# A change to a kernel

A Trainium2 kernel in raw Bass. Each change is traced through the code before it is run; then its result is given, and at the end why.

## The inputs

From the reference program:

~~~python
D_MODEL = 1024
BATCH = 1
SEQ = 512
DEPTH = 1
RWKV_HEADS = 8
RWKV_HEAD_DIM = 64
RWKV_DIM = RWKV_HEADS * RWKV_HEAD_DIM
RWKV_W_LORA = 64
RWKV_A_LORA = 64
RWKV_G_LORA = 128
RWKV_GN_EPS = 64e-5
MLA_HEADS = 8
MLA_Q_LORA = 256
MLA_KV_LORA = 128
MLA_NOPE_DIM = 64
MLA_ROPE_DIM = 32
MLA_V_DIM = 64
MLA_DIM = MLA_HEADS * MLA_V_DIM
ROPE_BASE = 10000.0
DIFF_HEADS = 4
DIFF_QK_DIM = 64
DIFF_V_DIM = 2 * DIFF_QK_DIM
DIFF_DIM = DIFF_HEADS * DIFF_V_DIM
REL_BUCKETS = 32
REL_MAX_DISTANCE = 128
D_FF = 2816
CONV_WIDTH = 3
N_BRANCHES = 3
Q_BLOCK = 128
NORM_EPS = 1e-6
RWKV_COLS = 3 * RWKV_DIM + RWKV_W_LORA + RWKV_A_LORA + RWKV_G_LORA
MLA_COLS = MLA_Q_LORA + MLA_KV_LORA + MLA_ROPE_DIM
DIFF_COLS = 2 * (DIFF_HEADS * 2 * DIFF_QK_DIM) + DIFF_DIM
GATE_COLS = N_BRANCHES * D_MODEL
IN_COLS = RWKV_COLS + MLA_COLS + DIFF_COLS + GATE_COLS
IN_SPLITS = (RWKV_COLS, RWKV_COLS + MLA_COLS, RWKV_COLS + MLA_COLS + DIFF_COLS)
DEPTH_2 = 2
HEAD_DIM = 64
NSA_HEADS = 8
def setup_inputs(seed=0):
    out = dict(first_inputs(seed))
    for name, value in second_inputs(seed + 1).items():
        if name != "x":
            out[name + "_2"] = value
    return out
def setup_inputs(seed=0):
    import zlib
    import numpy as np
    out = dict(_drawn_inputs(seed))
    spreads = {}
    factors = {'b_gate': 2.701,
     'rwkv_w2': 42.75,
     'rwkv_a0': 5.14,
     'rwkv_k_k': 21.028,
     'rwkv_k_a': 3.632,
     'rwkv_ln_w': 15.892,
     'rwkv_ln_b': 42.897,
     'mla_q_norm': 8.0,
     'mla_kv_norm': 8.0,
     'diff_subln': 12.096,
     'ffn_conv_b': 12.802,
     'cmp_pe_2': 8.0,
     'gm_ln_g_2': 4.086,
     'gm_ln_b_2': 4.77,
     'gm_bs_2': 3.224,
     'norm_ffn': 5.568}
    for name, (base, spread) in spreads.items():
        noise = np.random.default_rng([zlib.crc32(name.encode()), seed]).standard_normal(out[name].shape)
        drawn = base * np.exp(spread * noise) if base else spread * noise
        out[name] = jnp.asarray(drawn.astype(out[name].dtype))
    for name, factor in factors.items():
        out[name] = (out[name] * factor).astype(out[name].dtype)
    return out
~~~

## The kernel

This version passes the check below. Parts that the changes do not touch are left out, as marked.

~~~python
import math
from contextlib import ExitStack
from itertools import chain
import numpy as np
import concourse.bass as bass
from concourse import mybir
F32 = mybir.dt.float32
F32R = mybir.dt.float32r
BF16 = mybir.dt.bfloat16
I32 = mybir.dt.int32
ALU = mybir.AluOpType
ACT = mybir.ActivationFunctionType
AX = mybir.AxisListType.X
MUL, ADD, SUB, MAX = ALU.mult, ALU.add, ALU.subtract, ALU.max
T = 512
# ... lines 16 to 18 left out
NST = 5
NWS = 3
HID = 11
def c128(start):
    return np.arange(start, start + 128)
# ... lines 24 to 60 left out
def offsets(sizes):
    at, off = 0, {}
# ... lines 63 to 77 left out
    def activation(self, *a, **kw):
        return lambda eng: eng.activation(*a, **kw)
    def tensor_tensor(self, *a, **kw):
        return lambda eng: eng.tensor_tensor(*a, **kw)
# ... lines 82 to 91 left out
    def tensor_copy(self, *a, **kw):
        return lambda eng: eng.tensor_copy(*a, **kw)
# ... lines 94 to 100 left out
class Prog:
    ENG = ("pe", "act", "dve", "pool", "sp")
    def __init__(self, nc, ctx):
        self.nc = nc
        self.q = {e: [] for e in self.ENG}
        self.sem = {e: ctx.enter_context(nc.semaphore("s_" + e)) for e in self.ENG}
        self.n = {e: 0 for e in self.ENG}
        self.seen = {e: {} for e in self.ENG}
# ... lines 109 to 114 left out
    def wait(self, e, toks):
        for tok in toks:
# ... lines 117 to 122 left out
            if self.seen[e].get(id(sem), 0) < v:
                self.seen[e][id(sem)] = v
                self.q[e].append(lambda eng, sem=sem, v=v: eng.wait_ge(sem, v))
    def emit(self, e, toks, fn, inc=True):
        self.wait(e, toks)
        fn = fn(QUEUED)
        if inc:
            self.n[e] += 1
            sem = self.sem[e]
            self.q[e].append(lambda eng: fn(eng).then_inc(sem, 1))
            return (sem, self.n[e])
        self.q[e].append(fn)
    def now(self, e):
        return (self.sem[e], self.n[e])
    def act(self, fn, *toks, alone=False):
        return self.emit("act", [None if alone else self.now("act"), *toks], fn)
    def dve(self, fn, *toks, alone=False):
        return self.emit("dve", [None if alone else self.now("dve"), *toks], fn)
# ... lines 141 to 144 left out
    def load(self, out, src, *toks, e="sp"):
        sem = self.semaphore(f"d{len(self.loads)}")
        self.wait(e, toks)
        self.q[e].append(lambda eng: eng.dma_start(out, src).then_inc(sem, 16))
        self.loads.append((sem, 16))
# ... lines 150 to 155 left out
    def bank(self):
        b = self.banks.pop(0)
        return Bank(self, b)
class Bank:
# ... lines 160 to 162 left out
    def mm(self, out, lhsT, rhs, start, stop, *toks, inc=False):
        toks = list(toks)
        if self.first:
            toks.append(self.k.bank_free[self.b])
            self.first = False
        return self.k.pe(lambda e: e.matmul(out, lhsT, rhs, start=start, stop=stop, skip_group_check=True), *toks, inc=inc)
    def tr(self, out, in_, ident, *toks, inc=False):
        toks = list(toks)
        if self.first:
            toks.append(self.k.bank_free[self.b])
            self.first = False
        return self.k.pe(lambda e: e.transpose(out, in_, ident), *toks, inc=inc)
    def free(self, *toks):
        self.k.bank_free[self.b] = list(toks)
        self.k.banks.append(self.b)
class Weights:
# ... lines 179 to 184 left out
        self.split = 0
# ... lines 186 to 189 left out
        self.ready = {}
        self.at = None
    def _is_raw(self, n):
        return self.plan[n] if self.plan is not None else self.raw[n]
    def _need(self, n):
        k = self.k
        total = len(self.plan) if self.plan is not None else n + 1
        while self.split < total:
# ... lines 198 to 211 left out
            else:
                self.nsplit += 1
                st, wh, wl = self.stage[m % NST], self.wh[w], self.wl[w]
# ... lines 215 to 221 left out
    def _load(self, n, sem, dst):
        self.k.q["sp"].append(lambda eng: eng.dma_start(dst, self.k.wdram[n]).then_inc(sem, 16))
# ... lines 224 to 237 left out
    def wide(self, spec, n512=True):
        assert len(self.specs) % 4 == 0
        name, idx, rows, cols = spec
# ... lines 241 to 247 left out
    def slab(self, name, idx, row, col):
        assert self.last()
        for j in range(8):
            _, tok = self.block((name, idx, c128(row), c128(col + 128 * j)), raw=True)
# ... lines 252 to 263 left out
class Arena:
    def __init__(self, base, at, cols):
        self.base, self.at, self.end = base, at, cols
    def t(self, cols):
        a = self.at
        self.at += cols
        assert self.at <= self.end, (self.at, self.end)
        return self.base[:, a:a + cols]
    def ts(self, n, cols):
        return [self.t(cols) for _ in range(n)]
def fe(spec_cols, name, idx, kt, mt_rows=None):
    return [(name, idx, c128(k * 128) if mt_rows is None else mt_rows[k * 128:(k + 1) * 128], spec_cols) for k in range(kt)]
class Net:
    def __init__(self, k, W, mem):
        self.k, self.W, self.m = k, W, mem
        self.kc, self.vec = mem["kc"], mem["vec"]
# ... lines 280 to 282 left out
        self.AH = [mem["AH"][:, t * T:(t + 1) * T] for t in range(12)]
        self.AL = [mem["AL"][:, t * T:(t + 1) * T] for t in range(12)]
    def C(self, name, a=0, b=None):
        at, n = self.m["koff"][name]
        return self.kc[:, at + a:at + (n if b is None else b)]
    def V(self, name, i):
        at, n = self.m["voff"][name]
        assert i < n
        return self.vec[:, at + i:at + i + 1]
    def linear(self, specs, hi, lo, ready):
        W, k = self.W, self.k
        b = k.bank()
        for i, s in enumerate(specs):
            wh, wl, tok = W.block(s)
            end = i == len(specs) - 1
            b.mm(b.ap, wh, hi[i], i == 0, False, tok, ready[i] if isinstance(ready, list) else ready)
            b.mm(b.ap, wh, lo[i], False, False)
            last = b.mm(b.ap, wl, hi[i], False, end, inc=end or W.last())
            if W.last():
                W.used(last)
        return b, last
# ... lines 304 to 307 left out
    def split(self, src, hi, lo, *toks):
        k = self.k
        a = k.act(lambda e: e.activation(hi, src, ACT.Copy), *toks, alone=True)
        return k.dve(lambda e: e.tensor_tensor(lo, src, hi.bitcast(F32), SUB), a, *toks, alone=True)
    def sums_start(self, tmp=None):
        self.ss = dict(b=self.k.bank(), tmp=tmp or self.m["nrm"][0:2], held=None, n=0, pe=[None, None])
    def _sums_mm(self, stop):
        s, k = self.ss, self.k
        sq, tok, i = s["held"]
        s["pe"][i % 2] = s["b"].mm(s["b"].ap, self.C("ones"), sq, i == 0, stop, tok, inc=True)
    def sums_add(self, x, tok):
# ... lines 319 to 321 left out
        sq = s["tmp"][i % 2]
# ... lines 323 to 338 left out
    def norm_split(self, src, gain, rs, tmp, hi, lo, tok, shift=None):
# ... lines 340 to 342 left out
        def rest(s, i, a):
# ... lines 344 to 364 left out
    def softmax_factor(self, st, tok, gate=None):
# ... lines 366 to 382 left out
    def turn(self, P, nk, PT, tok, pt_free, rows=128):
# ... lines 384 to 390 left out
    def ffn(self, up, down, act_tile, resid, ready, fill=iter(())):
        k, W = self.k, self.W
        for half in range(2):
            done_before = k.now("pe")
            ready2 = []
            for j in range(HID):
                g = half * HID + j
                bg, tg = self.linear(fe(c128(g * 128), *up, 8), self.HH, self.HL, ready)
# ... lines 399 to 413 left out
def rwkv(net, A, oR, ready):
    k, W, C, V = net.k, net.W, net.C, net.V
# ... lines 416 to 428 left out
    def stream(raw):
# ... lines 430 to 432 left out
        def act(fn, *toks):
            last["act"] = k.act(fn, own("act"), *toks, alone=True)
            return last["act"]
        def dve(fn, *toks):
            last["dve"] = k.dve(fn, own("dve"), *toks, alone=True)
            return last["dve"]
# ... lines 439 to 444 left out
        def mm(b, out, lhsT, rhs, *toks):
            last["pe"] = b.mm(out, lhsT, rhs, True, True, *toks, inc=True)
            return last["pe"]
        def pairs(b, lhsT, rhs, *toks, rhs_fixed=None):
            for c in range(NC):
                cc = slice(64 * c, 64 * c + 64)
                for p in range(2):
                    rows = slice(64 * p, 64 * p + 64)
# ... lines 453 to 473 left out
        def part(hp, hs, rkv, tiles, S, U, tS):
# ... lines 475 to 505 left out
            dve(lambda e: e.tensor_scalar(s["sq"], s["sq"], 1e-12, None, MAX), a)
# ... lines 507 to 519 left out
            tb = dve(lambda e: e.scalar_tensor_tensor(s["sq"], rt, V("r_k", hp), s["kn"], MUL, MUL))
# ... lines 521 to 602 left out
            for c in range(NC):
                cc = slice(64 * c, 64 * c + 64)
                b = k.bank()
                for p in range(2):
                    rows = slice(64 * p, 64 * p + 64)
                    t1 = b.mm(b.ap[rows, 0:64], s["W1T"][rows, cc], S[rows, :], True, True, a, tS, inc=p == 1)
# ... lines 609 to 612 left out
                both = [slice(64 * p, 64 * p + 64) for p in range(2)]
                for r in both:
                    bY.mm(bY.ap[r, cc], S[r, :], s["Rt"][r, cc], True, False)
                for r in both:
                    bY.mm(bY.ap[r, cc], s["Vk"][r, cc], s["RKT"][r, cc], False, False)
                for r in both:
                    b2.mm(b2.ap[r, 0:64], s["Kk"][r, cc], s["Vk"][r, cc], True, False)
                for r in both:
                    b2.mm(b2.ap[r, 0:64], s["Bk"][r, cc], U[r, :], False, True, tU)
                for r in both:
                    tY = bY.mm(bY.ap[r, cc], U[r, :], s["RBT"][r, cc], False, True, inc=r is both[1])
# ... lines 624 to 630 left out
            t1 = mm(b, b.ap[:, 0:HT], C("bones"), s["y"], a)
# ... lines 632 to 634 left out
            a = act(lambda e: e.activation(s["sq"], s["y"], ACT.Square), v)
            b = k.bank()
            t1 = mm(b, b.ap[:, 0:HT], C("bones"), s["sq"], a)
            v = dve(lambda e: e.tensor_scalar(s["sq"], b.ap[:, 0:HT], 1.0 / 64, 64e-5, MUL, ADD), t1)
            b.free(v)
            yield
            a = act(lambda e: e.activation(s["sq"], s["sq"], ACT.Sqrt), v)
            dve(lambda e: e.reciprocal(s["sq"], s["sq"]), a)
            dve(lambda e: e.tensor_tensor(s["y"], s["y"], s["sq"], MUL))
# ... lines 644 to 650 left out
    t = proj(12, wa, k.now("dve"))
    twa = act(lambda e: e.activation(wa[0:64, :], wa[0:64, :], ACT.Tanh), t)
    t = proj(13, gs)
    tgs = act(lambda e: e.activation(gs, gs, ACT.Sigmoid), t)
    k.wait("act", [k.now("dve")])
    runs = [r((2 * i, 2 * i + 1), A.ts(3, 512), A.ts(18, HT), A.t(64), A.t(64))
            for i, r in enumerate((run, stream(raw[1])[2]))]
# ... lines 658 to 665 left out
def rope(net, tab_c, tab_s, perm, src_bank, tok, x, out, tmp, rows=slice(0, 128), n=512, scale=1.0):
    k = net.k
    a = k.act(lambda e: e.activation(x, src_bank.ap[:, 0:n], ACT.Copy, scale=scale), tok, k.now("dve"), k.now("pe"))
    src_bank.free(a)
    b = k.bank()
    t = b.mm(b.ap[:, 0:n], perm, x, True, True, a, inc=True)
# ... lines 672 to 676 left out
    return k.dve(lambda e: e.tensor_tensor(out, x, tmp, ADD), k.now("pe"), k.now("act"))
def mla(net, A, oM, ready):
    k, W, C, V = net.k, net.W, net.C, net.V
    m = net.m
    base = 1792
    cosT, sinT = A.ts(2, 512)
    ang, tmp, t2, kr, tr = m["nrm"][1:6]
    posi = tmp.bitcast(I32)
    tp = k.load(posi, k.dram["pos"].partition_broadcast(128), e="pool")
    k.dve(lambda e: e.tensor_copy(ang, posi), tp)
    k.dve(lambda e: e.tensor_scalar(ang, ang, C("invf"), None, MUL))
# ... lines 688 to 690 left out
    for out, shift in ((sinT, 0.0), (cosT, math.pi / 2)):
        k.dve(lambda e, shift=shift: e.tensor_scalar(kf, ang, 1.0 / (2 * math.pi), shift / (2 * math.pi), MUL, ADD), k.now("act"))
# ... lines 693 to 701 left out
    tcs = k.dve(lambda e: e.tensor_scalar(sinT, sinT, C("sgn1"), None, MUL), a)
    cq, ckv = A.ts(2, 512), A.t(512)
    for i, dst in enumerate(cq + [ckv]):
        b, t = net.linear(fe(c128(base + i * 128), "w_in", (0,), 8), net.HH, net.HL, ready)
        a = k.act(lambda e, b=b, dst=dst: e.activation(dst, b.ap, ACT.Copy), t)
        b.free(a)
    kcols = np.tile(np.arange(base + 384, base + 416), 4)
    b, t = net.linear(fe(kcols, "w_in", (0,), 8), net.HH, net.HL, ready)
    rope(net, cosT, sinT, C("perm32"), b, t, tmp, kr, tr)
    rs = t2
    mh, ml = m["MH"], m["ML"]
    t = net.rstd(cq, 256, 1e-6, (tmp, tr), rs, k.now("act"), k.now("dve"))
    tq = net.norm_split(cq, lambda i: V("q_norm", i), rs, (tmp, tr), mh[0:2], ml[0:2], t)
    t = net.rstd([ckv], 128, 1e-6, (tmp, tr), rs, k.now("act"), k.now("dve"))
    tn = net.norm_split([ckv], lambda i: V("kv_norm", i), rs, (tmp, tr), mh[2:3], ml[2:3], t)[0]
    qT, kT = [A.t(512) for _ in range(8)], [A.t(512) for _ in range(8)]
    scale = 96 ** -0.5
    for t4 in range(4):
        cols = np.concatenate([np.arange(h * 96, h * 96 + 64) for h in (2 * t4, 2 * t4 + 1)])
        b, t = net.linear(fe(cols, "mla_w_uq", (0,), 2), mh[0:2], ml[0:2], tq)
        for p in range(2):
            a = k.act(lambda e, b=b, p=p, q=qT[2 * t4 + p]: e.activation(q[0:64, :], b.ap[64 * p:64 * p + 64, :], ACT.Copy, scale=scale), t)
        b.free(a)
    for t2_ in range(2):
        cols = np.concatenate([np.arange(h * 96 + 64, h * 96 + 96) for h in range(4 * t2_, 4 * t2_ + 4)])
        b, t = net.linear(fe(cols, "mla_w_uq", (0,), 2), mh[0:2], ml[0:2], tq)
        rope(net, cosT, sinT, C("perm32"), b, t, tmp, None, tr, scale=scale)
        for r in range(4):
            rows = slice(32 * r, 32 * r + 32)
            k.dve(lambda e, rows=rows, q=qT[4 * t2_ + r]: e.tensor_tensor(q[64:96, :], tmp[rows, :], tr[rows, :], ADD))
    for t4 in range(4):
        cols = np.concatenate([np.arange(h * 128, h * 128 + 64) for h in (2 * t4, 2 * t4 + 1)])
        b, t = net.linear(fe(cols, "mla_w_ukv", (0,), 1), mh[2:3], ml[2:3], tn)
        for p in range(2):
            a = k.act(lambda e, b=b, p=p, q=kT[2 * t4 + p]: e.activation(q[0:64, :], b.ap[64 * p:64 * p + 64, :], ACT.Copy), t)
            k.act(lambda e, q=kT[2 * t4 + p]: e.activation(q[64:96, :], kr[64:96, :], ACT.Copy), k.now("dve"))
        b.free(a)
    vcols = np.concatenate([np.arange(h * 128 + 64, h * 128 + 128) for h in range(8)])
    Vt = A.ts(4, 512)
    wide(net, [("mla_w_ukv", (0,), c128(0), vcols)], mh[2:3], ml[2:3], Vt, tn)
# ... lines 742 to 748 stand in the diff
    def s1(it):
        it["b"] = k.bank()
        it["t1"] = net.causal_mm(it["b"], it["i"], it["hd"]["q"], it["hd"]["k"], ready2)
    def s2(it):
        j, n = it["n"] % NB, (it["i"] + 1) * 128
        P = it["P"] = Pb[j][:, 0:n]
        it["te"] = net.softmax_exp(it["b"].ap[:, 0:n], P, st[j], it["t1"], pf[j])
        it["b"].free(it["te"])
    def s2b(it):
        P, f = it["P"], net.softmax_factor(st[it["n"] % NB], it["te"])
        it["t2"] = k.dve(lambda e: e.tensor_scalar(P, P, f, None, MUL))
    def s3(it):
        j = it["n"] % NB
        it["PT"] = PTb[j]
        it["t3"], pf[j] = net.turn(it["P"], it["i"] + 1, it["PT"], it["t2"], ptf[j])
    obank = [None]
    def s4(it):
        h, i = it["hd"]["h"], it["i"]
        if h % 2 == 0 and i == 0:
            obank[0] = k.bank()
        o = obank[0]
        out = o.ap[64 * (h % 2):64 * (h % 2) + 64, i * 128:(i + 1) * 128]
        for kt in range(i + 1):
            t = o.mm(out, it["hd"]["V"][kt], it["PT"][:, kt * 128:(kt + 1) * 128], kt == 0, kt == i, it["t3"], inc=kt == i)
        ptf[it["n"] % NB] = t
        if h % 2 == 1 and i == 3:
            a = k.act(lambda e, dst=oM[h // 2], o=o: e.activation(dst, o.ap, ACT.Copy), t)
            o.free(a)
    yield from net.pipeline(items, [s1, s2, s2b, s3, s4], OFFSETS)
def wide(net, specs, hi, lo, dst, tok, evac=None):
    k, W = net.k, net.W
    banks = [k.bank() for _ in range(4)]
    for i, s in enumerate(specs):
        wh, wl, tw = W.wide(s)
        end = i == len(specs) - 1
        for tb in range(4):
            b, tt = banks[tb], slice(tb * 128, tb * 128 + 128)
            b.mm(b.ap, hi[i][:, tt], wh, i == 0, False, tw, tok[i] if isinstance(tok, list) else tok)
            b.mm(b.ap, lo[i][:, tt], wh, False, False)
            t = b.mm(b.ap, hi[i][:, tt], wl, False, end, inc=True)
        if W.last():
            W.used(t)
    for tb in range(4):
        b = banks[tb]
        if evac is None:
            a = k.act(lambda e, b=b, tb=tb: e.activation(dst[tb], b.ap, ACT.Copy), t, k.now("dve"))
            b.free(a)
        else:
# ... lines 797 to 802 stand in the diff
def rel_bias(net, A, bias):
    k = net.k
    NC = 1280
    lim = []
    for bkt in range(1, 32):
        if bkt < 16:
            lim.append(bkt)
        else:
            lim.append(next(n for n in range(16, 4096) if min(31, 16 + int(math.log(n / 16) / math.log(8) * 16 + 1e-9)) >= bkt))
    rb = A.t(128)
    trb = k.load(rb, k.dram["rel"].partition_broadcast(128), e="pool")
    dl = A.t(128)
    scr = net.m["nrm_all"]
    dist, msk = scr[:, 0:NC], scr[:, NC:2 * NC]
    posr, pcol = bias[0][:, 0:512], bias[0][:, 512:516]
    tp = k.load(posr.bitcast(I32), k.dram["pos"].partition_broadcast(128), e="pool")
    tp2 = k.load(pcol.bitcast(I32), k.dram["posc"], e="pool")
    k.dve(lambda e: e.tensor_scalar(posr.bitcast(I32), posr.bitcast(I32), -1, None, ALU.bitwise_xor), tp)
    for i in range(4):
        n = (i + 1) * 128
        dd = dist[:, OFF[i]:OFF[i] + n]
        k.dve(lambda e, i=i, n=n, dd=dd: e.tensor_tensor(
            dd.bitcast(I32), posr[:, 0:n].bitcast(I32), pcol[:, i:i + 1].bitcast(I32).to_broadcast([128, n]), ADD), tp2)
        k.dve(lambda e, dd=dd: e.tensor_scalar(dd, dd.bitcast(I32), 1.0, None, ADD))
    k.dve(lambda e: e.tensor_tensor(dl[:, 4:128], rb[:, 4:128], rb[:, 0:124], SUB), trb)
    for h in range(4):
        k.dve(lambda e, h=h: e.tensor_scalar(bias[h], dist, 0.0, rb[:, h:h + 1], MUL, ADD))
    for bkt in range(1, 32):
        k.dve(lambda e, n=lim[bkt - 1]: e.tensor_scalar(msk, dist, float(n), None, ALU.is_ge))
        for h in range(4):
            k.dve(lambda e, h=h, c=4 * bkt + h: e.scalar_tensor_tensor(bias[h], msk, dl[:, c:c + 1], bias[h], MUL, ADD))
            yield
def diff(net, A, oD, bias, ready):
    k, W, C, V = net.k, net.W, net.C, net.V
    base = 1792 + 416
    lt = A.t(4)
    lam = A.t(4)
# ... lines 840 to 843 left out
    t = b.mm(b.ap[:, 0:2], C("ones")[0:64, :], lam[0:64, 0:2], True, True, v, inc=True)
# ... lines 845 to 849 left out
    qT, kT, Vt = A.ts(4, 512), A.ts(4, 512), A.ts(4, 512)
    for i, dst in enumerate(qT + kT):
        b, t = net.linear(fe(c128(base + i * 128), "w_in", (0,), 8), net.HH, net.HL, ready)
        a = k.act(lambda e, b=b, dst=dst, i=i: e.activation(dst, b.ap, ACT.Copy, scale=0.125 if i < 4 else 1.0), t)
        b.free(a)
    wide(net, [("w_in", (0,), c128(kk * 128), np.arange(base + 1024, base + 1536)) for kk in range(8)], net.HH, net.HL, Vt, ready)
    ready2 = k.barrier()
    NB = 3
    Pb, PTb, st = A.ts(2 * NB, 512), A.ts(NB, 512), A.ts(2 * NB, 4)
    on, sq = net.m["nrm"][2:4]
    pf, ptf = [None] * NB, [None] * NB
    items = [dict(h=h, i=i, n=4 * h + i) for h in range(4) for i in range(4)]
    def s1(it):
        h, i = it["h"], it["i"]
        it["b"], it["t"] = [], []
        for mp in range(2):
            rows = slice(64 * mp, 64 * mp + 64)
            b = k.bank()
            it["b"].append(b)
            it["t"].append(net.causal_mm(b, i, qT[h][rows, :], kT[h][rows, :], ready2))
    def s2(it):
        h, i, j = it["h"], it["i"], it["n"] % NB
        n = (i + 1) * 128
        for mp in range(2):
            P, b = Pb[2 * j + mp][:, 0:n], it["b"][mp]
            v = k.dve(lambda e: e.tensor_tensor(P, b.ap[:, 0:n], bias[h][:, OFF[i]:OFF[i] + n], ADD), it["t"][mp], pf[j], alone=True)
            b.free(v)
            it["v", mp] = v
        for mp in range(2):
            P = Pb[2 * j + mp][:, 0:n]
            it["te", mp] = net.softmax_exp(P, P, st[2 * j + mp], it["v", mp], None)
    def s2b(it):
        j, n = it["n"] % NB, (it["i"] + 1) * 128
        P0, P1 = (Pb[2 * j + mp][:, 0:n] for mp in range(2))
        f0 = net.softmax_factor(st[2 * j], it["te", 0])
        f1 = net.softmax_factor(st[2 * j + 1], it["te", 1], gate=nlam)
# ... lines 886 to 888 left out
    def s3(it):
        j = it["n"] % NB
        it["PT"] = PTb[j]
        it["t3"], pf[j] = net.turn(it["P"], it["i"] + 1, it["PT"], it["t2"], ptf[j])
    obank = [None]
    def s4(it):
# ... lines 895 to 898 left out
        for kt in range(i + 1):
            t = o.mm(o.ap[:, i * 128:(i + 1) * 128], Vt[kt][:, h * 128:h * 128 + 128], it["PT"][:, kt * 128:(kt + 1) * 128],
                     kt == 0, kt == i, it["t3"], inc=kt == i)
        ptf[it["n"] % NB] = t
        if i == 3:
            a = k.act(lambda e, o=o: e.activation(on, o.ap, ACT.Copy), t, k.now("dve"))
            o.free(a)
            t = net.rstd([on], 128, 1e-5, net.m["nrm"][0:2], sq, a)
            k.dve(lambda e: e.tensor_tensor(on, on, sq, MUL), t)
            k.dve(lambda e, h=h: e.tensor_scalar(oD[h], on, V("subln", 0), 0.8, MUL, MUL))
    yield from net.pipeline(items, [s1, s2, s2b, s3, s4], DIFF_OFFSETS)
def merge_first(net, A, oAll, ready, fill):
    k, W, C, V = net.k, net.W, net.C, net.V
    base = 1792 + 416 + 1536
    rdy = [net.split(oAll[j], net.AH[j], net.AL[j]) for j in range(12)]
    mg = A.ts(8, 512)
    gt, tm = net.m["nrm"][3:5], net.m["nrm"][5]
    n = 0
    for m in range(8):
        for br, nm in enumerate(("w_branch_rwkv", "w_branch_mla", "w_branch_diff")):
            b, t = net.linear(fe(c128(base + br * 1024 + m * 128), "w_in", (0,), 8), net.HH, net.HL, ready)
            g = gt[n % 2]
            n += 1
            a = k.act(lambda e, b=b, g=g, i=br * 8 + m: e.activation(g, b.ap, ACT.Sigmoid, bias=V("b_gate", i)), t, k.now("dve"))
            b.free(a)
            b, t = net.linear(fe(c128(m * 128), nm, (0,), 4), net.AH[4 * br:4 * br + 4], net.AL[4 * br:4 * br + 4], rdy[4 * br:4 * br + 4])
            dst = mg[m] if br == 0 else tm
            v = k.dve(lambda e, b=b, g=g, dst=dst: e.tensor_tensor(dst, g, b.ap, MUL), t, a)
            b.free(v)
            if br:
                k.dve(lambda e, m=m: e.tensor_tensor(mg[m], mg[m], tm, ADD))
            next(fill, None)
    project_back(net, mg, "w_o", (0,), lambda m, b: (lambda e: e.tensor_tensor(net.X[m], b.ap, net.X[m], ADD)))
def project_back(net, mg, name, idx, into):
    k = net.k
    pe = k.now("pe")
    rdy = [net.split(mg[m], net.HH[m], net.HL[m], k.now("dve"), pe) for m in range(8)]
    net.sums_start()
    for m in range(8):
        b, t = net.linear(fe(c128(m * 128), name, idx, 8), net.HH, net.HL, rdy)
# ... lines 939 to 942 left out
def first_block(net):
    k, V, C, X = net.k, net.V, net.C, net.X
    nrm = net.m["nrm"]
# ... lines 946 to 948 left out
    t = net.sums_end(D, 1e-6, nrm[2])
    ready = net.norm_split(X, lambda i: V("norm_mix", i), nrm[2], nrm[3:6], net.HH, net.HL, t)
    k.barrier()
    o = net.m["arena"]().ts(12, 512)
    bias = net.m["arena"](net.m["ncols"] - 4 * 1280).ts(4, 1280)
    fill = modulation(net, 0, net.m["cs"], net.m["x_room"]().ts(4, 1024))
    A = net.m["arena"](4 * T)
    gb = rel_bias(net, A, bias)
    for n, _ in enumerate(rwkv(net, A, o[0:4], ready)):
# ... lines 958 to 960 left out
    for g in (gb, fill):
        for _ in g:
            pass
    k.barrier()
    for _ in diff(net, net.m["arena"](8 * T), o[4:8], bias, ready):
        pass
    k.barrier()
    for _ in mla(net, net.m["arena_m"](12 * T), o[8:12], ready):
        pass
    k.barrier()
    for i in range(8):
        k.wait("dve", [k.load(X[i], k.dram["xT"][i], k.now("pe"), k.now("pool"))])
    fill1 = modulation(net, 1, net.m["cs"], net.m["arena"]().ts(4, 1024))
    merge_first(net, net.m["arena_a"](12 * T), o[0:4] + o[8:12] + o[4:8], ready, fill1)
    k.barrier()
    A = net.m["arena_a"](8 * T)
    t = net.sums_end(D, 1e-6, nrm[2])
    ready = net.norm_split(X, lambda i: V("norm_ffn", i), nrm[2], nrm[3:6], net.HH, net.HL, t)
    u = [A.t(514) for _ in range(4)]
    cv = [A.t(512) for _ in range(4)]
    for x in u:
        k.dve(lambda e, x=x: e.memset(x[:, 0:2], 0.0))
    def act_tile(g, bg, tg, bv, tv):
        par = 2 * (g % 2)
        vs = []
        for j, (b, t, col) in enumerate(((bg, tg, g), (bv, tv, 22 + g))):
            x, y = u[par + j], cv[par + j]
            k.act(lambda e: e.activation(x[:, 2:514], b.ap, ACT.Copy), t, k.now("dve"), alone=True)
            a = k.act(lambda e: e.activation(y, b.ap, ACT.Identity, scale=V("cw2", col), bias=V("cb", col)), alone=True)
            b.free(a)
            k.dve(lambda e: e.scalar_tensor_tensor(y, x[:, 1:513], V("cw1", col), y, MUL, ADD), a, alone=True)
            vs.append(k.dve(lambda e: e.scalar_tensor_tensor(y, x[:, 0:512], V("cw0", col), y, MUL, ADD)))
        f = cv[par]
        a2 = k.act(lambda e: e.activation(f, f, ACT.Silu), vs[0], alone=True)
        return f, k.dve(lambda e: e.tensor_tensor(f, f, cv[par + 1], MUL), a2)
    net.ffn(("ffn_w_up", (0,)), ("ffn_w_down", (0,)), act_tile,
            lambda m, b, t: k.dve(lambda e: e.tensor_tensor(X[m], b.ap, X[m], ADD), t), ready)
    final_norm(net, "norm_final")
    net.sums_start()
    for x in X:
        net.sums_add(x, k.now("dve"))
    return fill1
def final_norm(net, gain):
    k, V, X = net.k, net.V, net.X
    rs = net.m["nrm"][2]
    t = net.sums_end(D, 1e-6, rs)
    for i in range(8):
        k.dve(lambda e, i=i: e.scalar_tensor_tensor(X[i], X[i], V(gain, i), rs, MUL, MUL), t, k.now("act"))
def modulation(net, l, cs, buf):
# ... lines 1010 to 1012 left out
    sems = [k.semaphore(f"ada{l}{i}") for i in range(2)]
    slots = [(jg, i) for jg in range(9) for i in range(8)]
    def fetch(n):
        jg, i = slots[n]
        src = k.dram["ada"][l, i * 128:(i + 1) * 128, jg * 1024:(jg + 1) * 1024]
        sem, dst = sems[n % 2], slab[n % 2]
        k.q["pool"].append(lambda eng: eng.dma_start(dst, src).then_inc(sem, 16))
    free = [k.now("pe"), k.now("pe")]
    k.wait("pool", [k.now(e) for e in ("pe", "act", "dve", "pool")])
    fetch(0)
    fetch(1)
    for n, (jg, i) in enumerate(slots):
        w, ac, c = slab[n % 2], acc[jg % 2], cs[:, i:i + 1]
        tok = (sems[n % 2], 16 * (n // 2 + 1))
        if i == 0:
            v = a = k.act(lambda e: e.activation(ac, w, ACT.Copy, scale=c), tok, net.m["tcs"], free[jg % 2], alone=True)
        else:
            a = k.act(lambda e: e.activation(w, w, ACT.Copy, scale=c), tok, alone=True)
# ... lines 1031 to 1035 left out
        if i == 7:
            for j in range(8):
                t = b.mm(b.ap[:, 8 * jg + j:8 * jg + j + 1], ac[:, 128 * j:128 * j + 128], net.C("ones", 0, 1), True, True, v, inc=j == 7)
            free[jg % 2] = t
    mod = net.m["mod"][l]
    at, _ = net.m["voff"][f"ada_b{l}"]
    v = k.dve(lambda e: e.tensor_tensor(mod[:, 0:72], b.ap[:, 0:72], net.vec[:, at:at + 72], ADD), t)
    b.free(v)
    for sub in range(3):
        ga, _ = net.m["voff"][f"g{l}{sub}"]
# ... lines 1046 to 1049 left out
def adanorm(net, mod, sub):
    k, X, nrm = net.k, net.X, net.m["nrm"]
    t = net.sums_end(D, 1e-6, nrm[2])
    return net.norm_split(X, lambda i: mod[:, 72 + 8 * sub + i:73 + 8 * sub + i], nrm[2], nrm[3:6], net.HH, net.HL, t,
                          shift=lambda i: mod[:, 24 * sub + i:24 * sub + i + 1])
def swiglu(net, l, sub, which, fill):
    k, X = net.k, net.X
    mod = net.m["mod"][l]
    k.barrier()
    ready = adanorm(net, mod, sub)
    f = net.m["arena_a"](8 * T).ts(3, 512)
    def act_tile(g, bg, tg, bv, tv):
        y = f[g % 3]
        a = k.act(lambda e: e.activation(y, bg.ap, ACT.Silu), tg, k.now("dve"), alone=True)
        bg.free(a)
        v = k.dve(lambda e: e.tensor_tensor(y, y, bv.ap, MUL), a, tv, alone=True)
        bv.free(v)
        return y, v
    net.ffn(("ffn_w_in_2", (l, which)), ("ffn_w_out_2", (l, which)), act_tile,
            lambda m, b, t: k.dve(lambda e: e.scalar_tensor_tensor(X[m], b.ap, mod[:, 24 * sub + 16 + m:24 * sub + 17 + m], X[m], MUL, ADD), t),
            ready, fill)
def mixer(net, l):
    k, W, C, V, X = net.k, net.W, net.C, net.V, net.X
    mod, nrm = net.m["mod"][l], net.m["nrm"]
    nm = ("mix_w_in_2", (l,))
    k.barrier()
    A = net.m["arena"]()
    yT = A.ts(8, 512)
# ... lines 1078 to 1084 stand in the diff
    k.wait("dve", [trope])
# ... lines 1086 to 1139 stand in the diff
        for i in range(4):
            for part in range(3):
                items.append(dict(h=h8, i=i, part=part, n=len(items)))
    def s1(it):
        h, i = it["h"], it["i"]
        rows = slice(64 * (h // 4), 64 * (h // 4) + 64)
        q = qT[h % 4][rows, :]
        b = it["b"] = k.bank()
        if it["part"] == 0:
            b.mm(b.ap[:, 0:31], q[:, i * 128:(i + 1) * 128], kcr[rows, 0:31], True, False, ready2)
            it["t"] = b.mm(b.ap[:, 0:31], net.m["identb"], net.m["cmpb"][:, 32 * i:32 * i + 31], False, True, inc=True)
        else:
            it["t"] = net.causal_mm(b, i, q, (ks if it["part"] == 1 else kw)[rows, :], ready2)
    def s2(it):
        h, i, part = it["h"], it["i"], it["part"]
        j = it["n"] % NB
        n = 31 if part == 0 else (i + 1) * 128
        P = it["P"] = Pb[j][:, 0:max(n, 32)]
        it["te"] = net.softmax_exp(it["b"].ap[:, 0:n], P[:, 0:n], st[j], it["t"], pf[j])
        it["b"].free(it["te"])
    def s2b(it):
        h, i, part = it["h"], it["i"], it["part"]
        P = it["P"] if part else it["P"][:, 0:31]
        f = net.softmax_factor(st[it["n"] % NB], it["te"], gate=Vs[i][:, 256 + 3 * h + part:257 + 3 * h + part])
        if part == 0 and i == 0:
            it["t2"] = k.dve(lambda e: e.scalar_tensor_tensor(P, P, f, C("cmpmul", 0, 31), MUL, MUL))
        else:
            it["t2"] = k.dve(lambda e: e.tensor_scalar(P, P, f, None, MUL))
    def s3(it):
        j = it["n"] % NB
        it["PT"] = PTb[j]
        nk, rows = (1, 31) if it["part"] == 0 else (it["i"] + 1, 128)
        it["t3"], pf[j] = net.turn(it["P"], nk, it["PT"], it["t2"], ptf[j], rows=rows)
    obank = [None]
    def s4(it):
        h, i, part = it["h"], it["i"], it["part"]
        g = h // 4
        if g == 0 and i == 0 and part == 0:
            obank[0] = k.bank()
        o = obank[0]
        out = o.ap[64 * g:64 * g + 64, i * 128:(i + 1) * 128]
        if part == 0:
            ptf[it["n"] % NB] = o.mm(out, vcr[g][0:31, :], it["PT"][0:31, 0:128], True, False, it["t3"], inc=True)
            return
        for kt in range(i + 1):
            vv = Vs[kt][:, 128 * (part - 1) + 64 * g:128 * (part - 1) + 64 * g + 64]
            t = o.mm(out, vv, it["PT"][:, kt * 128:(kt + 1) * 128], False, part == 2 and kt == i, it["t3"], inc=kt == i)
        ptf[it["n"] % NB] = t
# ... lines 1188 to 1223 stand in the diff
    uv = 1304
    for i in range(4):
        b, t = lin(c128(uv + i * 128))
        a = k.act(lambda e, b=b, i=i: e.activation(ug[i], b.ap, ACT.Gelu_apprx_tanh), t)
        b.free(a)
        yield
# ... lines 1230 to 1236 stand in the diff
        for p in range(2):
            tbs.append(k.load(bs[i][64 * p:64 * p + 64, :], k.dram["gbs"][l, 2 * i + p].partition_broadcast(64), e="pool"))
    def evg(tb, b, t):
# ... lines 1240 to 1246 stand in the diff
        v = k.dve(lambda e, tb=tb: e.tensor_scalar(vg[tb], vg[tb], st[:, 1:2], None, ADD))
        a = k.act(lambda e, tb=tb: e.activation(sq, vg[tb], ACT.Square, accum_out=st[:, 2:3]), v)
        v = k.dve(lambda e: e.tensor_scalar(st[:, 3:4], st[:, 2:3], 1.0 / 512, 1e-6, MUL, ADD), a)
        a = k.act(lambda e: e.activation(st[:, 4:5], st[:, 3:4], ACT.Sqrt), v)
        k.dve(lambda e: e.reciprocal(st[:, 5:6], st[:, 4:5]), a)
        k.dve(lambda e, tb=tb: e.scalar_tensor_tensor(vg[tb], vg[tb], st[:, 5:6], lng, MUL, MUL), tln)
        k.dve(lambda e, tb=tb: e.tensor_tensor(vg[tb], vg[tb], lnb, ADD))
        yield
    tri = C("triu").unsqueeze(1).to_broadcast([128, 8, 128])
    gw3 = gw.rearrange("p (g t) -> p g t", g=8)
    v = k.dve(lambda e: e.tensor_tensor(gw3, gw3, tri, MUL), tgw)
    for i in range(4):
        b = k.bank()
        for p in range(2):
            g = 2 * i + p
            for n in range(4):
                t = b.mm(b.ap[64 * p:64 * p + 64, n * 128:(n + 1) * 128], vg[n][:, 64 * g:64 * g + 64], gw[:, 128 * g:128 * g + 128],
                         True, True, v, inc=(p == 1 and n == 3))
        y = yT[4 + i]
        b4 = bs[i].unsqueeze(1).to_broadcast([128, 4, 128])
        r4 = "p (n t) -> p n t"
        k.dve(lambda e, b=b, y=y, b4=b4: e.tensor_tensor(y.rearrange(r4, n=4), b.ap.rearrange(r4, n=4), b4, ADD), t, tbs)
        b.free(k.now("dve"))
        k.dve(lambda e, y=y, i=i: e.tensor_tensor(y, y, ug[i], MUL))
        yield
def second_block(net, fill):
    swiglu(net, 0, 0, 0, fill)
    for _ in fill:
        pass
# ... lines 1276 to 1281 left out
def build(nc, ctx, plan, drams, psum_names):
# ... lines 1283 to 1286 left out
    def sb(name, cols, dt=F32, at=None):
        off = sb_at[0] if at is None else at
        size = cols * (2 if dt == BF16 else 4)
        if at is None:
# ... lines 1291 to 1296 left out
    mem["kc"], mem["vec"] = sb("kc", kn), sb("vec", vn)
    mem["mod"], mem["cs"] = [sb("mod0", 96), sb("mod1", 96)], sb("cs", 8)
    mem["identb"], mem["causalb"], mem["cmpb"] = (sb(n, 128, BF16) for n in ("identb", "causalb", "cmpb"))
    mem["X"] = sb("X", 8 * T)
    mem["HH"], mem["HL"] = sb("HH", 8 * T, F32R), sb("HL", 8 * T, F32R)
    mem["nrm_all"] = sb("nrm", 6 * T)
    mem["nrm"] = [mem["nrm_all"][:, t * T:(t + 1) * T] for t in range(6)]
    stage = [sb(f"st{i}", 1024) for i in range(NST)]
# ... lines 1305 to 1308 left out
    ncols = (end - base) // 4
    top = base + ncols * 4
    big = sb("arena", ncols, F32, at=base)
    mem["ncols"] = ncols
    a_at = top - 2 * 12 * T * 4
    mem["AH"] = sb("AH", 12 * T, F32R, at=a_at)
    mem["AL"] = sb("AL", 12 * T, F32R, at=a_at + 12 * T * 4)
    m_at = top - 2 * 3 * T * 4
    MH, ML = sb("MH", 3 * T, F32R, at=m_at), sb("ML", 3 * T, F32R, at=m_at + 3 * T * 4)
    mem["MH"] = [MH[:, i * T:(i + 1) * T] for i in range(3)]
    mem["ML"] = [ML[:, i * T:(i + 1) * T] for i in range(3)]
    mem["x_room"] = lambda: Arena(mem["X"], 0, 8 * T)
    mem["arena"] = lambda at=0: Arena(big, at, ncols)
    mem["arena_a"] = lambda at=0: Arena(big, at, ncols - 2 * 12 * T)
    mem["arena_m"] = lambda at=0: Arena(big, at, ncols - 2 * 3 * T)
    k.psum = [ctx.enter_context(nc.psum_tensor(f"ps{i}_{psum_names}", [128, T], F32))[:, :] for i in range(8)]
    W = Weights(k, plan, stage, wh, wl)
    net = Net(k, W, mem)
    boot = [k.load(mem["kc"], drams["kc"]), k.load(mem["vec"], drams["vec"])]
    for i in range(8):
        boot.append(k.load(net.X[i], drams["xT"][i]))
    for e in ("act", "dve", "pe"):
        k.wait(e, boot)
    k.act(lambda e: e.activation(mem["identb"], net.C("ident"), ACT.Copy))
    k.act(lambda e: e.activation(mem["causalb"], net.C("causal"), ACT.Copy))
    k.boot = k.act(lambda e: e.activation(mem["cmpb"], net.C("cmpadd"), ACT.Copy))
# ... lines 1335 to 1337 left out
    at, _ = voff["c"]
    mem["tcs"] = k.act(lambda e: e.activation(cs, net.vec[:, at:at + 8], ACT.Silu))
    second_block(net, first_block(net))
    done = k.now("dve")
    outs = []
    for i in range(8):
        outs.append(k.load(drams["out"][i], net.X[i], done))
# ... lines 1345 to 1348 left out
def program(nc, drams, plan, tag):
    with ExitStack() as ctx:
# ... lines 1351 to 1353 left out
        assert len(plan) == len(W.raw)
# ... lines 1355 to 1366 left out
def pack_weights(specs, inputs):
    n = (len(specs) + 7) // 8
    out = np.zeros((n, 128, 8, 128), np.float32)
    for i, s in enumerate(specs):
        if s is None:
            continue
        name, idx, rows, cols = s
        w = inputs[name][idx]
        r0 = rows[0]
        src = w[r0:r0 + 128] if rows[-1] == r0 + 127 else w[rows]
        if cols[0] >= 0 and cols[-1] == cols[0] + 127:
            out[i // 8, :, i % 8, :] = src[:, cols[0]:cols[0] + 128]
        else:
            ok = cols >= 0
            out[i // 8, :, i % 8, np.flatnonzero(ok)] = src[:, cols[ok]].T
    return out.reshape(n, 128, 1024)
def lay_out(inputs):
# ... lines 1384 to 1386 left out
    arr["kc"] = np.concatenate([tab[n] for n, _ in const_sizes()], axis=1)
    arr["vec"] = np.concatenate([a[i][idx].reshape(n, 128).T for _, i, idx, n in VECS], axis=1)
    arr["xT"] = np.ascontiguousarray(a["x"][0].T).reshape(8, 128, T)
    arr["w2a2"] = np.concatenate([a["rwkv_w2"][0], a["rwkv_a2"][0]], axis=0)
    arr["g2"] = a["rwkv_g2"][0]
    arr["pos"] = a["positions"][0]
    arr["posc"] = a["positions"][0].reshape(4, 128).T
    arr["ada"] = a["ada_w_2"]
    arr["rel"] = a["rel_bias"].reshape(128)
    arr["lam"] = a["diff_lambda"][0].T
    w1 = a["cmp_w1_2"].transpose(0, 1, 3, 2, 4).reshape(2, 2, 64, 4096)
# ... lines 1398 to 1405 left out
def kernel(**inputs):
# ... lines 1407 to 1414 left out
    W = program(dry, declare(dry, arrays), None, "dry")
# ... lines 1416 to 1421 left out
~~~

## The check

Each version is built for the chip and then run in the instruction-level simulator with its race detector on. The run must end, and the outputs must be finite and agree with the reference within bounds. A version can fail by a data race, a semaphore race, a deadlock, NaN or inf, wrong values, a read of memory that it has not written, or a refusal by the build. The simulator fills memory that was never written with NaN and refuses most reads of bytes that still belong to an earlier tile. The race detector takes semaphore waits and drains, with what follows from them, as order. Queue order serves between TensorE's matmuls and transposes, except in the row-tile case below; on another engine it does not order a compute instruction's write after an earlier compute instruction's read, whatever the distance. It also counts as data races, when nothing orders them, two engines on one PSUM bank and 32-partition quadrant, reads included; two matmuls from different row tiles of one tiling mode into one bank and quadrant; and two Pool instructions in which different Q7 cores both read or both write the same 16 partitions, the cores being counted from each operand's start partition. A wait on an engine's compute instruction covers its earlier compute instructions. Most reads of SBUF or PSUM bytes last written under another tensor's name are refused, padding included.

## Change 1, to the kernel above

~~~diff
--- before.py
+++ after.py
@@ -742,7 +742,6 @@
     net.finish_slab()
     heads = [dict(q=qT[h][0:96, :], k=kT[h][0:96, :], V=[v[:, 64 * h:64 * h + 64] for v in Vt], h=h) for h in range(8)]
     ready2 = k.barrier()
-    NB = 5
     Pb, PTb, st = m["nrm"][0:5], [cosT, sinT, cq[0], cq[1], ckv], A.ts(NB, 4)
     pf, ptf = [None] * NB, [None] * NB
     items = [dict(hd=hd, i=i, n=4 * hd["h"] + i) for hd in heads for i in range(4)]
@@ -797,6 +796,7 @@
             b.free(evac(tb, b, t))
     return k.now("act")
 SKEW = 0
+NB = 5
 OFFSETS = (0, 1, 2, 4, 5)
 DIFF_OFFSETS = (0, 0, 1, 2, 3)
 OFF = [0, 128, 384, 768]
@@ -1078,7 +1078,15 @@
     cs2 = A.t(1024)
     trope = k.load(cs2, k.dram["rope2"], e="pool")
     cos2, sin2 = cs2[:, 0:512], cs2[:, 512:1024]
-    w1, pe_, w2 = A.ts(2, 4096), A.ts(2, 32), A.ts(2, 64)
+    qT, (ks, kw), kvc, Vs = A.ts(4, 512), A.ts(2, 512), A.t(1024), A.ts(4, 512)
+    kc, vc = kvc[:, 0:512], kvc[:, 512:1024]
+    pe_, w2, kcr, vcr, st = A.ts(2, 32), A.ts(2, 64), A.t(32), A.ts(2, 64), A.ts(NB, 4)
+    h2, hT, tc = nrm[0], [nrm[1][:, 32 * i:32 * i + 32] for i in range(4)], nrm[1][:, 128:160]
+    bs = [nrm[5][:, 128 * i:128 * i + 128] for i in range(4)]
+    st2 = A.t(8)
+    w1 = net.m["arena"](net.m["ncols"] - 23 * T).ts(2, 4096)
+    assert A.at <= net.m["ncols"] - 23 * T
+    room = [w1[0][:, c:c + 512] for c in (2560, 3072, 3584)] + [w1[1][:, c:c + 512] for c in (0, 512, 1024)]
     tw1 = [[k.load(w1[j], k.dram["cw1"][l, j], e="pool"), k.load(pe_[j], k.dram["cpe"][l, j], e="pool"),
             k.load(w2[j], k.dram["cw2"][l, j], e="pool")] for j in range(2)]
     ready = adanorm(net, mod, 1)
@@ -1086,54 +1094,59 @@
     def lin(cols):
         return net.linear(fe(cols, *nm, 8), net.HH, net.HL, ready)
     x, tmp = nrm[0:2]
-    qT = A.ts(4, 512)
     for i in range(4):
         b, t = lin(np.concatenate([np.arange(64 * i, 64 * i + 64), np.arange(64 * (i + 4), 64 * (i + 4) + 64)]))
         rope(net, cos2, sin2, C("perm64"), b, t, x, qT[i], tmp, scale=0.125)
     kv = 512
-    (ks, kw), kvc = A.ts(2, 512), A.t(1024)
-    kc, vc = kvc[:, 0:512], kvc[:, 512:1024]
     for dst, j in ((ks, 2), (kw, 4)):
         b, t = lin(c128(kv + j * 128))
         rope(net, cos2, sin2, C("perm64"), b, t, x, dst, tmp)
+    tkv = []
     for dst, j in ((kc, 0), (vc, 1)):
         b, t = lin(c128(kv + j * 128))
-        a = k.act(lambda e, b=b, dst=dst: e.activation(dst, b.ap, ACT.Copy), t)
-        b.free(a)
-    Vs = A.ts(4, 512)
+        tkv.append(k.act(lambda e, b=b, dst=dst: e.activation(dst, b.ap, ACT.Copy), t))
+        b.free(tkv[-1])
     cols = np.concatenate([c128(kv + 3 * 128), c128(kv + 5 * 128), np.arange(1280, 1304), np.full(232, -1)])
     def ev(tb, b, t):
         a = k.act(lambda e: e.activation(Vs[tb][:, 0:256], b.ap[:, 0:256], ACT.Copy), t, k.now("dve"))
         return k.act(lambda e: e.activation(Vs[tb][:, 256:280], b.ap[:, 256:280], ACT.Sigmoid))
     wide(net, [(nm[0], nm[1], c128(i * 128), cols) for i in range(8)], net.HH, net.HL, None, ready, evac=ev)
-    hT, kcr, vcr, xc, tc = A.ts(4, 32), A.t(32), A.ts(2, 64), A.t(32), A.t(32)
     bk = k.bank()
     for j, src in ((0, kc), (1, vc)):
-        s16 = src.rearrange("p (n r) -> p n r", r=16)
+        halves = []
+        for half in range(2):
+            x = nrm[2 + 2 * j + half]
+            pos = pe_[j][:, 16 * half:16 * half + 16].unsqueeze(1).to_broadcast([128, 32, 16])
+            r16 = "p (n r) -> p n r"
+            v = k.dve(lambda e, x=x, pos=pos, src=src: e.tensor_tensor(x.rearrange(r16, r=16), src.rearrange(r16, r=16), pos, ADD),
+                      tw1[j], tkv[j], k.now("pe"))
+            halves.append(x.rearrange(r16, r=16))
         b = k.bank()
         for i in range(32):
-            t = b.mm(b.ap[:, 0:1], w1[j][0:64, 128 * i:128 * i + 128], pe_[j][0:64, i:i + 1], i == 0, i == 31, tw1[j], inc=i == 31)
-        v = k.dve(lambda e: e.tensor_copy(xc[:, 30 + j:31 + j], b.ap[:, 0:1]), t)
+            for g in range(2):
+                rows = slice(64 * g, 64 * g + 64)
+                t = b.mm(b.ap[0:31, 128 * g:128 * g + 128], halves[i // 16][rows, i // 16:i // 16 + 31, i % 16],
+                         w1[j][rows, 128 * i:128 * i + 128], i == 0, i == 31, v, tw1[j], inc=i == 31)
+        h = h2[:, 256 * j:256 * j + 256]
+        a = k.act(lambda e, b=b, h=h: e.activation(h[0:31, :], b.ap[0:31, 0:256], ACT.Silu), t, k.now("pe"), k.now("dve"))
+        b.free(a)
+        b = k.bank()
+        for g in range(2):
+            t = b.tr(b.ap[:, 32 * g:32 * g + 31], h[0:31, 128 * g:128 * g + 128], C("ident")[0:31, 0:31], a, inc=True)
+        for g in range(2):
+            v = k.dve(lambda e, b=b, g=g, j=j: e.tensor_copy(hT[2 * j + g][:, 0:31], b.ap[:, 32 * g:32 * g + 31]), t)
         b.free(v)
         for g in range(2):
-            rows = slice(64 * g, 64 * g + 64)
-            b = k.bank()
-            for i in range(32):
-                t = b.mm(b.ap[:, 0:31], w1[j][rows, 128 * i:128 * i + 128], s16[rows, i // 16:i // 16 + 31, i % 16],
-                         i == 0, i == 31, k.now("act"), inc=i == 31)
-            a = k.act(lambda e: e.activation(hT[2 * j + g][:, 0:31], b.ap[:, 0:31], ACT.Silu, bias=xc[:, 30 + j:31 + j]), v, t)
-            b.free(a)
             if j == 0:
-                tk = bk.mm(bk.ap[rows, 0:31], w2[j], hT[g][:, 0:31], True, True, a, inc=True)
+                tk = bk.mm(bk.ap[64 * g:64 * g + 64, 0:31], w2[j], hT[g][:, 0:31], True, True, v, inc=True)
             else:
                 b = k.bank()
-                t = b.mm(b.ap[0:31, 0:64], hT[2 + g][:, 0:31], w2[j], True, True, a, inc=True)
-                a = k.act(lambda e: e.activation(vcr[g][0:31, :], b.ap[0:31, 0:64], ACT.Copy), t)
+                t = b.mm(b.ap[0:31, 0:64], hT[2 + g][:, 0:31], w2[j], True, True, v, inc=True)
+                a = k.act(lambda e, b=b, g=g: e.activation(vcr[g][0:31, :], b.ap[0:31, 0:64], ACT.Copy), t)
                 b.free(a)
     rope(net, C("ccos", 0, 31), C("csin", 0, 31), C("perm64"), bk, tk, kcr[:, 0:31], kcr[:, 0:31], tc[:, 0:31], n=31)
     ready2 = k.barrier()
-    NB = 5
-    Pb, PTb, st = [w1[0][:, 512 * i:512 * i + 512] for i in range(NB)], [w1[1][:, 512 * i:512 * i + 512] for i in range(NB)], A.ts(NB, 4)
+    Pb, PTb = [w1[0][:, 512 * i:512 * i + 512] for i in range(NB)], [w1[1][:, 1536 + 512 * i:2048 + 512 * i] for i in range(NB)]
     pf, ptf = [None] * NB, [None] * NB
     items = []
     for h8 in (0, 4, 1, 5, 2, 6, 3, 7):
@@ -1188,36 +1201,42 @@
         if g == 1 and i == 3 and part == 2:
             a = k.act(lambda e, dst=yT[h % 4], o=o: e.activation(dst, o.ap, ACT.Copy), t)
             o.free(a)
-    rest = [w[:, c:c + 512] for w in w1 for c in (2560, 3072, 3584)] + [cos2, sin2]
-    side = gmlp(net, l, A, lin, yT, ready, rest[0:4], rest[4:8], kvc)
+    za = 1304 + 1024
+    mg = [room[0], room[1], cos2, sin2, kc, vc] + net.m["arena"](net.m["ncols"] - 7 * T).ts(2, 512)
+    def merge(br, pn, rows, hi, lo, rdy, gt):
+        seen = [None, None]
+        for m in range(8):
+            b, t = lin(c128(za + br * 1024 + m * 128))
+            g = gt[m % 2]
+            a = k.act(lambda e: e.activation(g, b.ap, ACT.Sigmoid), t, seen[m % 2], alone=True)
+            b.free(a)
+            yield
+            b, t = net.linear(fe(c128(m * 128), pn, (l,), 4, rows), hi, lo, rdy)
+            v = k.dve(lambda e: e.tensor_tensor(g if br == 0 else mg[m], g, b.ap, MUL), t, a)
+            b.free(v)
+            if br == 0:
+                v = k.dve(lambda e: e.tensor_tensor(mg[m], mg[m], g, ADD))
+            seen[m % 2] = v
+            yield
+    def gated():
+        yield from gmlp(net, l, lin, yT, ready, room[0:4], room[4:6] + [cos2, sin2], kvc, bs, st2)
+        free = [k.now("pe"), k.now("dve")]
+        rdy = [net.split(yT[4 + j], net.AH[8 + j], net.AL[8 + j], *free) for j in range(4)]
+        yield from merge(1, "proj_b_2", None, net.AH[8:12], net.AL[8:12], rdy, nrm[0:2])
+    side = gated()
     for n, _ in enumerate(net.pipeline(items, [s1, s2, s2b, s3, s4], OFFSETS)):
         if n % 3 == 2:
             next(side, None)
     for _ in side:
         pass
     k.barrier()
-    rdy = [net.split(yT[j], net.AH[j], net.AL[j]) for j in range(8)]
-    mg = net.m["arena_a"](8 * T).ts(8, 512)
-    gt, tm = nrm[3:5], nrm[5]
-    za = 1304 + 1024
+    rdy = [net.split(yT[j], net.AH[j], net.AL[j]) for j in range(4)]
     prow = np.concatenate([np.concatenate([np.arange(64 * i, 64 * i + 64), np.arange(64 * (i + 4), 64 * (i + 4) + 64)]) for i in range(4)])
-    n = 0
-    for m in range(8):
-        for br, (pn, rows) in enumerate((("proj_a_2", prow), ("proj_b_2", None))):
-            b, t = lin(c128(za + br * 1024 + m * 128))
-            g = gt[n % 2]
-            n += 1
-            a = k.act(lambda e, b=b, g=g: e.activation(g, b.ap, ACT.Sigmoid), t, k.now("dve"))
-            b.free(a)
-            b, t = net.linear(fe(c128(m * 128), pn, (l,), 4, rows), net.AH[4 * br:4 * br + 4], net.AL[4 * br:4 * br + 4], rdy[4 * br:4 * br + 4])
-            dst = mg[m] if br == 0 else tm
-            v = k.dve(lambda e, b=b, g=g, dst=dst: e.tensor_tensor(dst, g, b.ap, MUL), t, a)
-            b.free(v)
-            if br:
-                k.dve(lambda e, m=m: e.tensor_tensor(mg[m], mg[m], tm, ADD))
+    for _ in merge(0, "proj_a_2", prow, net.AH[0:4], net.AL[0:4], rdy, nrm[0:2]):
+        pass
     project_back(net, mg, "w_out_2", (l,),
                  lambda m, b: (lambda e: e.scalar_tensor_tensor(X[m], b.ap, mod[:, 40 + m:41 + m], X[m], MUL, ADD)))
-def gmlp(net, l, A, lin, yT, ready, ug, vg, gw):
+def gmlp(net, l, lin, yT, ready, ug, vg, gw, bs, st):
     k, W, C = net.k, net.W, net.C
     nm = ("mix_w_in_2", (l,))
     nrm = net.m["nrm"]
@@ -1230,7 +1249,6 @@
     lng, lnb = nrm[2:4]
     tln = [k.load(lng, k.dram["lng"][l].partition_broadcast(128), e="pool"),
            k.load(lnb, k.dram["lnb"][l].partition_broadcast(128), e="pool")]
-    bs = A.ts(4, 128)
     tgw = k.load(gw, k.dram["gws"][l], e="pool")
     tbs = []
     for i in range(4):
@@ -1240,7 +1258,7 @@
         return k.act(lambda e: e.activation(vg[tb], b.ap, ACT.Gelu_apprx_tanh), t)
     wide(net, [(nm[0], nm[1], c128(i * 128), np.arange(uv + 512, uv + 1024)) for i in range(8)], net.HH, net.HL, None, ready, evac=evg)
     yield
-    st, sq = A.t(8), nrm[4]
+    sq = nrm[4]
     for tb in range(4):
         v = k.dve(lambda e, tb=tb: e.tensor_reduce(st[:, 0:1], vg[tb], AX, ADD), k.now("act"))
         k.dve(lambda e: e.tensor_scalar(st[:, 1:2], st[:, 0:1], -1.0 / 512, None, MUL))
~~~

### Trace

1. The hunks, in order.
- Hunks 1 and 2: `NB = 5` moves from `mla` to module level. `diff` keeps its local `NB = 3`.
- Hunk 3: `mixer` allocates its tiles up front. `w1` moves to `ncols - 23*T`, `room` is carved from `w1`, and `h2`, `hT`, `tc`, `bs` move into `nrm`.
- Hunk 4: the compression MLP is rewritten. VectorE adds the positions into `nrm[2..5]`, both groups `g` go into one bank, then Silu, a transpose and copies follow. `PTb` moves to `w1[1][:, 1536:4096]`.
- Hunk 5: the merge is split into branch 1 (inside the side generator, with `AH/AL[8:12]`) and branch 0 after the barrier. `mg` is built from reused tiles.
- Hunks 6 and 7: `gmlp` no longer allocates `bs` and `st`, which it receives as arguments.

2. `NB`. `mla` and `mixer` no longer assign it, so both read the module value 5. `st = A.ts(NB, 4)` in hunk 3 gets five tiles. This one closes on the module line.

3. Layout in columns, with N = `ncols` and T = 512. `A` holds `yT` 4096, `cs2` 1024, `qT` 2048, `ks`/`kw` 1024, `kvc` 1024, `Vs` 2048, then 64 + 128 + 32 + 128 + 20 + 8 = 380, which gives 11644. The assert needs N ≥ 11644 + 11776 = 23420. In `first_block`, `arena_a(12*T)` takes eight tiles below N − 24T, so N ≥ 44T = 22528 is all the printed lines give. The lines that fix N are left out, so the assert cannot be settled.

4. The new compression matmuls. The loop is `for i in range(32): for g in range(2)`, with `rows = slice(64 * g, 64 * g + 64)`, and every output goes to one bank `b`.
- i = 0, g = 0: out is `b.ap[0:31, 0:128]`, lhsT is `halves[0][0:64, 0:31, 0]`, rhs is `w1[j][0:64, 0:128]`, start is true.
- i = 0, g = 1: out is `b.ap[0:31, 128:256]`, operands on partitions 64:128, start is true.
- i = 16, g = 0: lhsT is `halves[1][0:64, 1:32, 0]`, rhs columns 2048:2176.
- i = 31, g = 1: lhsT is `halves[1][64:128, 1:32, 15]`, rhs columns 3968:4096.

Shapes are K = 64, M = 31, N = 128, and the indices stay inside the 32 × 16 view. The operands are fp32 SBUF on matching partitions and the output is PSUM, so each matmul is legal taken alone.

5. Are the g = 0 and g = 1 matmuls ordered? The Trainium skill, page "TensorE: Matmul & The Clock Gate", states that the row position of a tile follows the partition where `lhsT` and `rhs` start, and the column position follows the output's start partition. So g = 0 is row tile 0, g = 1 is row tile 64, and both write partitions 0:31, which is quadrant 0 of the same bank. The tokens passed are `v` (VectorE), `tw1[j]` (DMA) and, on the first call, `bank_free`. None is a TensorE token, and `inc=i == 31` means no increment exists before the last trip. The Trainium skill, page "PSUM — Partial Sum Buffer", states that different row tiles cannot use one bank at the same time, that software must synchronise them, and that such a pair was measured to raise the collision error. The check counts this pair as a data race and does not accept queue order across row tiles. The removed code took `b = k.bank()` inside the `g` loop, which gave each row tile its own bank. That separation is gone, and the pair at j = 0, i = 0 is unordered on every schedule.

6. The accumulation flags of the same loop. Both groups set start at i = 0 in one bank and quadrant. The same PSUM page says a starting matmul clears the written-bits of the whole bank on the quadrants it writes. The g = 1 start therefore clears the bits of columns 0:128, and the g = 0 matmul at i = 1 overwrites instead of adding. The i = 0 term of group 0 is lost for both j. This is a second, certain fault in values, visible only at the final comparison.

7. Accesses before that pair. The add into `nrm[2 + 2*j + half]` waits on `tw1[j]`, `tkv[j]` and `k.now("pe")`. `adanorm` used `nrm[2]` and `nrm[3:6]` on ScalarE and VectorE. `tkv[0]` is a later ScalarE instruction and covers the earlier ones, and `k.dve` waits on its own previous instruction. The broadcast reads `pe_[j]` on all 128 partitions, where the old code read `[0:64]`; the load writes the whole tile, and the host layout of `cpe` is left out. The `w1` loads now land on bytes that are also `AH`/`AL`. They follow the `k.barrier()` at the head of `mixer` and write under the name `arena` before the matmuls read them. Nothing printed fails ahead of step 5.

8. The rest of hunk 4. The Silu into `h2` (`nrm[0]`) waits on `t`, `k.now("pe")` and `k.now("dve")`, which covers the `rope` uses of that tile. The two transposes both start at partition 0, so they are one row tile, write columns 0:31 and 32:63, and do not accumulate. The copies wait on the last transpose `t` and the bank is freed on the last copy. `hT` takes `nrm[1]` columns 0:128 and `tc` 128:160, with no overlap. The `bk` matmuls are K = 128 into partitions 0:64 and 64:128, separate quadrants.

9. Reused tiles. `w1[0]` spans N − 23T to N − 15T and `w1[1]` N − 15T to N − 7T. `Pb` uses `w1[0]` 0:2560 and `room[0:3]` 2560:4096. `room[3:6]` uses `w1[1]` 0:1536 and `PTb` 1536:4096. `AH` starts at N − 24T, so `AH[8:12]` spans N − 16T to N − 12T, which is `room[2:6]`. Those are `ug[2]`, `ug[3]`, `vg[0]`, `vg[1]`, finished when `free` is taken. `AL[8:12]` spans N − 4T to N, clear of `PTb`. `mg[0:2]` sit at N − 18T to N − 16T and `mg[6:8]` at N − 7T to N − 5T. After the barrier `AH[0:4]` spans N − 24T to N − 20T and `AL[0:4]` N − 12T to N − 8T, which miss every `mg` tile. Each region is written under its reading name first.

10. The merge. Branch 1 writes `mg[m] = g * b`, and branch 0 forms `g * b` in place and adds it, so the sum is unchanged. `seen[m % 2]` holds the Sigmoid at m = 2 until the VectorE read from m = 0 is done. The first writes to `nrm[0:2]` come after the `ready2` barrier. The `bs` loads into `nrm[5]` carry no token, and whether `k.barrier()` covers the Pool queue is left out. This place lies after step 5 in any case.

11. Weighing. The space assert of step 3 would come first if it failed, but nothing printed shows that it does. The row-tile pair of step 5 is certain and is met at j = 0, i = 0 of the first `mixer`, before any output is compared. The lost term of step 6 ranks second. The forecast is a data race on one PSUM bank and quadrant.

Verdict before the run: it fails with a data race (chance of passing: 3 in 100).

### Result

The version failed with a data race.

~~~text
PsumBankConflict: PSUM bank conflict (core 0): PE WRITE(ps6_run) and the earlier PE WRITE(ps6_run) both use PSUM bank 6, partitions 0-31, and nothing orders them: the earlier instruction is PE instruction #7966 and engine PE is only synchronized with PE instructions through #7965. PSUM collision: two Tensor Engine matmuls from different row tiles (stationary operands at SBUF partitions 0 and 64, tiling mode 64x32) write the same PSUM bank quadrant (partitions 0-30 and 0-30) without ordering. The PE array runs different row tiles of one tiling mode concurrently; on trn2 this is NRT error 1004 (PSUM_COLLISION) at 4 or more fp32 columns per matmul and silently wrong sums at 1-2 columns.
Prior Instruction I-22482 :  PE Matmult wait:S[d28]>=16 out=[dt.float32@ps6_run_set:[[512, 31], [1, 128]]] in=[dt.float32@arena_72_set+11648:[[23424, 64], [1, 128]], dt.float32@nrm_60_set+1024:[[3072, 64], [16, 31]]] start_tensor_calc=True stop_tensor_calc=False tile_size=(64, 32) tile_position=(0, 0) 
Current Instruction I-22483 :  PE Matmult out=[dt.float32@ps6_run_set+128:[[512, 31], [1, 128]]] in=[dt.float32@arena_72_set+1510784:[[23424, 64], [1, 128]], dt.float32@nrm_60_set+197632:[[3072, 64], [16, 31]]] start_tensor_calc=True stop_tensor_calc=False tile_size=(64, 32) tile_position=(64, 0) 
~~~

## Trying a fix

Step 5 found it: bank 6, partitions 0-30, is written by #7966 (I-22482, SBUF partition 0) and I-22483 (partition 64) with nothing between. A repair needs one bank per row tile; that also cures step 6's cleared bits. No other printed place repeats the slip.

~~~diff
--- before.py
+++ after.py
@@ -1122,13 +1122,15 @@
                       tw1[j], tkv[j], k.now("pe"))
             halves.append(x.rearrange(r16, r=16))
-        b = k.bank()
+        pair = [k.bank() for _ in range(2)]
         for i in range(32):
             for g in range(2):
                 rows = slice(64 * g, 64 * g + 64)
-                t = b.mm(b.ap[0:31, 128 * g:128 * g + 128], halves[i // 16][rows, i // 16:i // 16 + 31, i % 16],
-                         w1[j][rows, 128 * i:128 * i + 128], i == 0, i == 31, v, tw1[j], inc=i == 31)
+                t = pair[g].mm(pair[g].ap[0:31, 0:128], halves[i // 16][rows, i // 16:i // 16 + 31, i % 16],
+                               w1[j][rows, 128 * i:128 * i + 128], i == 0, i == 31, v, tw1[j], inc=i == 31)
         h = h2[:, 256 * j:256 * j + 256]
-        a = k.act(lambda e, b=b, h=h: e.activation(h[0:31, :], b.ap[0:31, 0:256], ACT.Silu), t, k.now("pe"), k.now("dve"))
-        b.free(a)
+        for g, b in enumerate(pair):
+            a = k.act(lambda e, b=b, h=h, g=g: e.activation(h[0:31, 128 * g:128 * g + 128], b.ap[0:31, 0:128], ACT.Silu),
+                      t, k.now("pe"), k.now("dve"))
+            b.free(a)
         b = k.bank()
         for g in range(2):
~~~

Each group now starts and accumulates in its own bank, so neither the collision nor the cleared bits remain. The token `t` counts both final increments, and the second Silu covers the first before the transposes. With `bk`, three banks of eight are held. The message's arena row of 23424 columns meets step 3's bound of 23420. Rows 64:128 of `pe_`, likely filled on the host, and the reused tiles are the remaining risk; a pass is likely. Chance of passing: 87 in 100.

The patched version passed the check.

The pass confirms that a bank for each `g` removes the collision and gives matching values; the patched version was not run on a chip. It cures the fault and adds no wait between the two row tiles; it gives up the shared bank and the single Silu per `j`. "A repair needs one bank per row tile" is too strict: by the check's rule, outputs in different quadrants of one bank would also do. That `pe_` rows 64:128 are filled was a guess at left-out lines. No other printed place needs mending.

## Why change 1 failed

The rule: two matmuls from different row tiles of one tiling mode may not write one PSUM bank and quadrant without an order between them. The message states it, and so does the Trainium skill, page "PSUM — Partial Sum Buffer". The earlier kernel took `b = k.bank()` inside the `g` loop, so each row tile had its own bank.

A chip would be harmed: the page and the message both give an error at 4 or more fp32 columns, and these matmuls write 128.

The trace in hindsight. The forecast was right, and step 5 decided it, at i = 0. Step 1 is loose in saying that `h2` moves into `nrm`: the removed lines have no `h2`, and the tile is new. Step 3 left the assert open on left-out lines; the printed row step 23424 fits `ncols` = 23424 ≥ 23420, and 23424 − 11776 = 11648 is the printed `w1[0]` offset, so j = 0. Steps 7 and 10 rested on left-out lines (the `cpe` layout, whether `k.barrier()` covers Pool); the patched version leaves the lines that depend on them unchanged and clears the check in the simulator. The lost term of step 6 was not run alone; the patched version removes it together with the collision.

To carry over. When a change merges matmuls from different row tiles of one tiling mode (here operands of 64 partitions that start at 0 and 64) into one PSUM bank, compare their output quadrants and look for a TensorE semaphore wait between them. Disjoint columns in the same bank and quadrant do not separate them.
